# A change to a kernel

A Trainium2 kernel in Tile. Each change is traced through the code before it is run; then its result is given, and at the end why.

## The inputs

From the reference program:

~~~python
D_MODEL = 1024
BATCH = 1
SEQ = 4096
DEPTH = 1
DEC_BATCH = 1
DEC_SEQ = 32
PAST_LEN = 4096
CHUNK = 64
WINDOW = 128
D_MIX = D_MODEL
ATTN_WIDTH = D_MIX // 2
GLA_WIDTH = D_MIX - ATTN_WIDTH
HEAD_DIM = 64
N_HEADS = ATTN_WIDTH // HEAD_DIM
N_KV_HEADS = 2
GQA_GROUP = N_HEADS // N_KV_HEADS
ROT_DIM = HEAD_DIM // 4
ROPE_THETA = 500000.0
GLA_HEADS = 4
GLA_DV = GLA_WIDTH // GLA_HEADS
GLA_DK = GLA_DV // 2
GLA_RANK = 16
GATE_TAU = 16.0
NORM_EPS = 1e-6
IN_SIZES = (N_HEADS * HEAD_DIM, N_KV_HEADS * HEAD_DIM, N_KV_HEADS * HEAD_DIM, ATTN_WIDTH,
            GLA_HEADS * GLA_DK, GLA_HEADS * GLA_DK, GLA_WIDTH, GLA_WIDTH, GLA_RANK)
D_IN = sum(IN_SIZES)
kernel_name = 'hymba_swa_sink_gla_streaming_step'
_drawn_inputs = setup_inputs
def setup_inputs(seed: int = 0) -> dict:
    key = jax.random.key(seed)
    ks = jax.random.split(key, 13)
    nrm = jax.random.normal
    f32 = jnp.float32
    return {
        'x_prompt': nrm(ks[0], (BATCH, SEQ, D_MODEL), f32),
        'x_sample': nrm(ks[1], (DEC_BATCH, DEC_SEQ, D_MODEL), f32),
        'cache_k': nrm(ks[2], (DEPTH, DEC_BATCH, WINDOW, N_KV_HEADS, HEAD_DIM), f32),
        'cache_v': nrm(ks[3], (DEPTH, DEC_BATCH, WINDOW, N_KV_HEADS, HEAD_DIM), f32),
        'state_gla': 0.5 * nrm(ks[4], (DEPTH, DEC_BATCH, GLA_HEADS, GLA_DK, GLA_DV), f32),
        'norm_pre_w': 1.0 + 0.01 * nrm(ks[5], (DEPTH, D_MODEL), f32),
        'w_in': nrm(ks[6], (DEPTH, D_MODEL, D_IN), f32) * (D_MODEL ** -0.5),
        'attn_sinks': 0.5 * nrm(ks[7], (DEPTH, N_HEADS), f32),
        'w_gk_up': nrm(ks[8], (DEPTH, GLA_RANK, GLA_HEADS * GLA_DK), f32) * (GLA_RANK ** -0.5),
        'b_gk': 0.1 * nrm(ks[9], (DEPTH, GLA_HEADS * GLA_DK), f32),
        'gla_norm_w': 1.0 + 0.01 * nrm(ks[10], (DEPTH, GLA_DV), f32),
        'w_out': nrm(ks[11], (DEPTH, D_MIX, D_MODEL), f32) * (D_MIX ** -0.5),
        'norm_post_w': 1.0 + 0.01 * nrm(ks[12], (DEPTH, D_MODEL), f32),
    }
def setup_inputs(seed=0):
    import zlib
    import numpy as np
    out = dict(_drawn_inputs(seed))
    spreads = {}
    factors = {'norm_pre_w': 3.659,
     'attn_sinks': 64.0,
     'gla_norm_w': 38.265,
     'norm_post_w': 46.317,
     'cache_k': 8.0,
     'cache_v': 8.0,
     'state_gla': 3.75}
    for name, (base, spread) in spreads.items():
        noise = np.random.default_rng([zlib.crc32(name.encode()), seed]).standard_normal(out[name].shape)
        drawn = base * np.exp(spread * noise) if base else spread * noise
        out[name] = __import__('jax').numpy.asarray(drawn.astype(out[name].dtype))
    for name, factor in factors.items():
        out[name] = (out[name] * factor).astype(out[name].dtype)
    return out
~~~

## The kernel

This version passes the check below. Parts that the changes do not touch are left out, as marked.

~~~python
from contextlib import ExitStack
import concourse.bass as bass
import concourse.tile as tile
from concourse import mybir
from concourse.masks import make_identity
from concourse._compat import with_exitstack
F32 = mybir.dt.float32
BF16 = mybir.dt.bfloat16
U8 = mybir.dt.uint8
F32R = mybir.dt.float32r
I32 = mybir.dt.int32
AF = mybir.ActivationFunctionType
# ... lines 13 to 15 left out
DRAM = bass.MemoryType.DRAM
P = 128
D = 1024
KC = D // P
SEQ = 4096
NS = 32
TB = 256
EPS = 1e-6
NA = 1280
# ... lines 25 to 53 left out
):
    nc = tc.nc
    T = SEQ + NS
    NBLK = SEQ // TB
    LAST = NBLK - 1
    SB = NBLK // 2
    XB = TB + NS
    GC = 260
    wp = ctx.enter_context(tc.tile_pool(name="wp", bufs=1))
    cp = ctx.enter_context(tc.tile_pool(name="cp", bufs=1))
    xp = ctx.enter_context(tc.tile_pool(name="xp", bufs=16))
    sp = ctx.enter_context(tc.tile_pool(name="sp", bufs=3))
    ep = ctx.enter_context(tc.tile_pool(name="ep", bufs=1))
    dp = ctx.enter_context(tc.tile_pool(name="dp", bufs=1, space=DRAM))
# ... lines 68 to 71 left out
    rs_d = dp.tile([T, 1], F32, name="rs_d")
# ... lines 73 to 77 left out
    xs_d = dp.tile([NBLK * 8, P, 2 * TB], F32, name="xs_d")
    xss_d = dp.tile([8, P, 2 * NS], F32, name="xss_d")
    COMBOS = ("V11", "V12", "S1", "S2", "S3", "V22", "S4")
# ... lines 81 to 90 stand in the diff
        "raw4": k_(10, 11, 18, 12, 0), "T4": k_(13, 1, 2), "c4": k_(3, 4, 7, 9, 14), "xo4": k_(16, 17, 5, 15, 8), "junk": k_(6),
    }
    turn = {}
    def sl(ring, shape, name, dt=F32):
        i = turn[ring] = turn.get(ring, -1) + 1
        slot = RINGS[ring][i % len(RINGS[ring])]
        return wp.tile(shape, dt, name=name, tag=slot)
    def xt(shape, name, dt=F32R):
        return xp.tile(shape, dt, name=name, tag="x")
    def el_tile(i, shape, name, dt=F32):
        return ep.tile(shape, dt, name=name, tag=f"e{i}")
    def w_tile(slot, shape, name):
        return wp.tile(shape, F32R, name=name, tag=f"w{slot}")
    def mm_bank(name):
        return pm.tile([P, 512], F32, name=name, tag="mm")
    def ch_bank(name):
        return pc.tile([P, 512], F32, name=name, tag="ch")
# ... lines 108 to 111 left out
        w_ = sp.tile([P, 4, width], F32, name=f"w_{tag}", tag=f"rw{width}", bufs=2)
# ... lines 113 to 115 left out
        nc.scalar.activation(r0, l, AF.Exp, scale=-0.5)
# ... lines 117 to 120 left out
    def split(hi, lo, src, eng=None):
        nc.scalar.activation(hi, src, AF.Copy)
        (eng or nc.vector).tensor_tensor(lo, src, hi.bitcast(F32), op=ALU.subtract)
    def split_w(hi, lo, st, scale):
        nc.scalar.activation(hi, st, AF.Copy, scale=scale)
        nc.vector.scalar_tensor_tensor(lo, st, scale, hi.bitcast(F32), op0=ALU.mult, op1=ALU.subtract)
    W = {}
    def w_combo(name, k, n):
        base = 8 * COMBOS.index(name) + 2 * k
        W.setdefault(name, [None] * 4)[k] = hl = [w_tile(base + s, [P, n], f"{name}_{k}{'hl'[s]}") for s in range(2)]
        return hl
# ... lines 132 to 134 left out
        for j, o_ in enumerate(outs):
# ... lines 136 to 140 left out
    def stage_a(c, ng, n, ev):
        c["Y"] = [mm_bank("psY")[:, :n] for _ in range(ng)]
        for t_, j in product(c["Y"], "V11", c["A11"], True):
            ev(c, "P1", j)
            yield t_
        c["X"] = [ch_bank("psX")[:, :n] for _ in range(ng)]
        for t_, j in product(c["X"], "V12", c["A12"], True):
            ev(c, "P2", j)
            yield t_
    def stage_b(c, ng, n, ev):
        for t_, j in product(c["Y"], "S2", c["T2"], False):
            ev(c, "P6", j)
            yield t_
        c["Z"] = [ch_bank("psZ")[:, :n] for _ in range(ng)]
        for t_, j in product(c["Z"], "S3", c["T3"], True):
            yield t_
        for t_, j in product(c["Y"], "S1", c["T1"], False):
            ev(c, "P5", j)
            yield t_
    def stage_c(c, ng, n, ev):
        for t_, j in product(c["Y"], "S4", c["A22"], False):
            ev(c, "P3", j)
            yield t_
        for t_, j in product(c["Z"], "V22", c["T4"], False):
            ev(c, "P4", j)
            yield t_
    def combos(q, ring, order):
        (A11, A12), (A21, A22) = q
        out = {}
        sub = lambda a, b, nm: (lambda t_: (nc.vector.tensor_tensor(t_, a, b, op=ALU.subtract), t_)[1])(sl(ring, [P, 4, P], nm))
        t_ = {"A11": A11, "A12": A12, "A22": A22}
        t_["T1"] = sub(A21, A11, "T1")
        t_["T2"] = sub(A22, t_["T1"], "T2")
        t_["T3"] = sub(A22, A21, "T3")
        t_["T4"] = sub(A12, t_["T2"], "T4")
        for nm in order:
            hl = out[nm] = [xt([P, 4, P], nm + s) for s in "hl"]
            split(*hl, t_[nm], nc.gpsimd)
        return out
    ORDER = ("A11", "A12", "T2", "T3", "T1", "A22", "T4")
    def quarter(ring, src, t0):
        st = sl(ring, [P, 4, P], "xq")
# ... lines 183 to 189 left out
        st = sl(ring, [P, KC, NS], "xs")
# ... lines 191 to 193 left out
        d_ = sp.tile([P, 4, NS], F32, name="xd", tag="half", bufs=1)
# ... lines 195 to 197 left out
    def sample_rows(stk, std, ng, n):
        outs = {}
        for c_ in range(2):
            for j in range(ng):
                o_ = outs[c_, j] = mm_bank("pss")[:, :n]
                for k in range(KC):
                    x_ = std[:, k - 4] if c_ and k >= 4 else stk[:, k]
                    name = (("V11", "V12"), ("S1", "V22"))[c_][k // 4]
                    for hl in range(2):
                        nc.tensor.matmul(o_, x_, W[name][k % 4][hl][:, j * n : j * n + n], start=(k == 0 and hl == 0), stop=(k == KC - 1 and hl == 1))
                yield 16 * n / 2.4
        return outs
# ... lines 210 to 249 stand in the diff
            for i, (a, b) in enumerate(((wh, hs[k]), (wh, ls[k]), (wl, hs[k]))):
                nc.tensor.matmul(ps, a, b[:, :n], start=(k == 0 and i == 0), stop=(k == KC - 1 and i == 2))
# ... lines 252 to 263 left out
    def silu_gate(x_, e):
        nc.scalar.activation(e, x_, AF.Exp, scale=-1.0)
        nc.scalar.activation(e, e, AF.Ln, bias=1.0)
# ... lines 267 to 322 stand in the diff
        A11 = quarter("raw1", h0, 0)
        nc.sync.dma_start(npre_sb, npre)
        nc.sync.dma_start(lrs, w_in[:, c0 + 1024 : c0 + 1040].rearrange("(c p) n -> p c n", p=P))
# ... lines 326 to 336 left out
        nc.vector.tensor_tensor(D2, A22, A21, op=ALU.subtract)
        put("A22", A22)
        put("D1", D1)
# ... lines 340 to 348 stand in the diff
        q = [[None, None], [None, None]]
# ... lines 350 to 434 stand in the diff
    def consts():
        ident = cp.tile([P, P], F32, name="ident")
        make_identity(nc, ident)
# ... lines 438 to 448 left out
        for e_ in range(2):
            nc.sync.dma_start(sk[64 * e_ : 64 * e_ + 64], sinks[:, e_ * 4 : e_ * 4 + 4].to_broadcast([64, 4]))
        nsk = cp.tile([P, 4], F32, name="nsk")
        nc.vector.tensor_scalar(nsk, sk, -1.0, None, op0=ALU.mult)
        G.update(ident=ident, gnw=gnw_sb, bgk=bgk_sb, msk=msk, ones=ones_c, sk=sk, nsk=nsk)
    def gla_consts():
        rst = sl("rst", [P, 512], "rst", BF16)
        nc.gpsimd.memset(rst, 1.0)
# ... lines 457 to 470 stand in the diff
            nc.gpsimd.memset(t_, 0.0)
        G["p"] = sl("F", [P, 2, P], "S0p")
        nc.gpsimd.memset(G["p"], 0.0)
    def t_weights(key, slots, cols):
        w = W[key] = [None] * KC
        def part(k):
            st = sl("raw", [P, 512], "wst")
            nc.sync.dma_start(st, w_in[k * P : (k + 1) * P, cols : cols + 512])
            w[k] = [w_tile(s_, [P, 512], f"{key}{k}{'hl'[i]}") for i, s_ in enumerate(slots(k))]
            split_w(w[k][0], w[k][1], st, npre_sb[:, k : k + 1])
        return part
    def weights2():
        g_ = t_weights("ga", lambda k: (2 * k, 2 * k + 1), 768)
        q_ = t_weights("qk", lambda k: (16 + 2 * k, 17 + 2 * k), NA)
        return [lambda k=k: g_(k) for k in range(KC)] + [lambda k=k: q_(k) for k in (4, 5, 6, 7, 0, 1, 2, 3)]
    def load2(blk):
        nt = XB if blk == SB else TB
        t0 = blk * TB
# ... lines 489 to 503 left out
        cs = []
        for key, t0, n in [("p", t0, TB)] + ([("s", SEQ, NS)] if blk == SB else []):
            ntl, pt = max(1, n // P), min(n, P)
            ring = "vg" if key == "p" else "smp"
# ... lines 508 to 514 stand in the diff
                tv, tg = [sl(ring, [P, 2, GC], nm) for nm in ("vf", "xg")]
                if pt < P:
# ... lines 517 to 523 left out
    def decay(c, wait=12500):
        key, n = c["key"], c["n"]
        ntl, pt = max(1, n // P), min(n, P)
        smp = key == "s"
        gt = G["gts"][G["nb"] % 2]
# ... lines 529 to 534 stand in the diff
        nc.scalar.activation(gt[32:48, :n], pt_[:16, :n], AF.Copy)
        nc.vector.tensor_tensor(gt[64:80, :n], pt_[:16, :n], gt[0:16, :n].bitcast(F32), op=ALU.subtract)
        yield 4000
        pu = ch_bank("psu").rearrange("p (c t) -> p c t", t=TB)
        ta, tb = [sp.tile([P, 2, NS], F32, name=nm + "s", tag=nm + "s", bufs=1) if smp else sl("dec", [P, 2, TB], nm) for nm in ("ta", "tb")]
        for j in range(2):
            nc.tensor.matmul(pu[:, j, :n], G["wu"][:, j * P : (j + 1) * P], gt[:, :n], start=True, stop=True)
# ... lines 542 to 544 left out
        nc.scalar.activation(ta, ta, AF.Exp, scale=-1.0)
        nc.scalar.activation(ta, ta, AF.Ln, bias=1.0)
        nc.gpsimd.tensor_tensor(tb, tb, ta, op=ALU.subtract)
        cm = sp.tile([P, 2, 2], F32, name="cm", tag="cm", bufs=2)
        if n == TB:
            nc.vector.tensor_tensor_scan(ta.rearrange("p a t -> p (a t)"), G["rst"], tb.rearrange("p a t -> p (a t)"), 0.0, op0=ALU.mult, op1=ALU.add)
# ... lines 551 to 556 left out
                nc.vector.tensor_tensor_scan(ta[:, j], G["rst"][:, 1 : 1 + n], tb[:, j], 0.0, op0=ALU.mult, op1=ALU.add)
            nc.vector.memset(cm, 0.0)
        fm = sp.tile([P, 2, 2], F32, name="fm", tag="fm", bufs=3)
        nc.scalar.activation(tb, ta, AF.Exp, scale=1.0 / 16)
        nc.scalar.activation(ta, ta, AF.Exp, scale=-1.0 / 16)
        nc.scalar.activation(fm, cm, AF.Exp, scale=1.0 / 16)
        el = sp.tile([P, 2, 2], F32, name="el", tag="el", bufs=3)
        for i in range(ntl):
# ... lines 565 to 572 stand in the diff
        smp = key == "s"
        ntl, pt = max(1, n // P), min(n, P)
        halves = [slice(64 * e_, 64 * e_ + 64) for e_ in range(2)]
        F_ = "smp" if smp else "F"
# ... lines 577 to 579 left out
        def scores(i):
# ... lines 581 to 596 left out
            kn = sl(F_, [P, 256], "kn")
# ... lines 598 to 601 left out
        def outputs(i, at, kn):
            tw = slice(i * P, i * P + pt)
            vf, sg = c["v"][i], c["g"][i]
# ... lines 605 to 611 stand in the diff
            Sn = sl(F_, [P, 2, P], "Sn")
            nc.vector.tensor_tensor(Sn, pu, Sm, op=ALU.add)
# ... lines 614 to 622 left out
            og = sl("smp" if smp else "og", [P, 512], "og")[:pt]
            for e_ in range(2):
                nc.scalar.activation(og.rearrange("p (a b e) -> p b a e", a=2, b=2)[:, e_], po[e_][:pt], AF.Square)
            s4 = sp.tile([P, 4], F32, name="s4", tag="s4", bufs=2)[:pt]
# ... lines 627 to 632 stand in the diff
            return og
        G["ne"] = G.get("ne", 0) + 1
        mx = sp.tile([P, 4, NS], F32, name="mxs", tag="half", bufs=1) if smp else el_tile(G["ne"] % 2, [P, 4, TB], "mxg")
# ... lines 636 to 661 left out
        hs, ls, cs = ld["hs"], ld["ls"], ld["cs"]
# ... lines 663 to 681 left out
            nc.vector.tensor_tensor(xa, src, c["R"].unsqueeze(1).to_broadcast([P, m, n]), op=ALU.mult)
# ... lines 683 to 686 left out
        for key, cc, use in gates + groups if blk == 0 else groups + gates:
# ... lines 688 to 707 left out
    A = dict(kb=None, v=None, open=[])
# ... lines 709 to 723 left out
            wq[k] = [w_tile(b_ + s_, [P, 512], f"aq{k}{'hl'[s_]}") for s_ in range(2)]
# ... lines 725 to 727 left out
        nt = XB if blk == SB else TB
# ... lines 729 to 739 left out
    def proj3(blk, loaded):
        hs, ls = loaded
        last = blk == SB
        cs = [dict(key="p", t0=blk * TB, n=TB, off=0, blk=blk, q=[])]
# ... lines 744 to 753 left out
                c["R"] = sp.tile([P, TB], F32, name="Ra", tag="Rp", bufs=2)
# ... lines 755 to 778 left out
                nc.gpsimd.tensor_copy(kb[:, :P], A["kb"][:, TB : TB + P])
# ... lines 780 to 783 left out
        def use_v(src, c):
            n = c["n"]
            c["vT"] = sp.tile([P, NS], F32, name="vTs", tag="vTs", bufs=1) if n < P else sl("vT", [P, TB], "vT")
            nc.vector.tensor_tensor(c["vT"], src[:, 0], c["R"], op=ALU.mult)
        def use_q(src, c):
            n, m = c["n"], src.shape[1]
            j = c["nq"] = c.get("nq", 0) + m
            if (j - m) % 2 == 0:
                c["q"].append(sl("q", [P, max(1, n // 64), 2, 64], "q"))
                if n < P:
# ... lines 794 to 802 stand in the diff
                    ps = mm_bank("psa")
                    yield from proj_T(ps[:, :XB], lambda k: [t_[:, cc : cc + P] for t_ in w[k]], hs, ls, XB)
                    for c in cs:
                        use(ps[:, c["off"] : c["off"] + c["n"]].unsqueeze(1), c)
            else:
# ... lines 808 to 810 left out
                if pair is kvs:
                    use_v(ps[:, 1:2], cs[0])
# ... lines 813 to 818 stand in the diff
        if blk == LAST:
            launch("p", attn_end())
    PR = 100
    def attn_chain(c):
        key, t0, n, blk, kb = c["key"], c["t0"], c["n"], c["blk"], c["kb"]
        ident, sk = G["ident"], G["sk"]
# ... lines 825 to 833 stand in the diff
        else:
# ... lines 835 to 859 stand in the diff
                return (o_ + P, 64, False, True) if u == 0 else (o_ + P, P, True, False)
            return (o_ + 64 * u, P + tq, True, True)
        def scores(i):
            mx = sp.tile([P, 2, 2, 2], F32, name="mx", tag="mx")
            ll = sp.tile([P, 2, 2, 2], F32, name="ll", tag="ll")
            pss = {}
            for u in range(nu):
                k0, nk, _, _ = parts(i, u)
                for g in range(2):
                    pss[u, g] = ch_bank("pss")[:, :384].rearrange("p (b k) -> p b k", b=2)
                for b in range(2):
                    for g in range(2):
                        r_ = slice(64 * g, 64 * g + 64)
                        nc.tensor.matmul(pss[u, g][:, b, :nk], c["q"][b][r_, 2 * i + u].rearrange("p j t -> p (j t)"), kb[r_, k0 : k0 + nk], start=True, stop=True)
                for g in range(2):
                    nc.vector.tensor_reduce(mx[:, u, g], pss[u, g][:, :, :nk], axis=AX.X, op=ALU.max)
            f_ = lambda t_: t_[:, :nu].rearrange("p u g b -> p u (g b)")
# ... lines 877 to 883 stand in the diff
            if smp:
                for g in range(2):
                    for b in range(2):
                        nc.gpsimd.memset(pps[g][b], 0.0)
            for u in range(nu):
                _, nk, tile_, _ = parts(i, u)
# ... lines 890 to 948 left out
        def finish(i, pT):
            with tc.high_priority(PR):
                values(i, pT)
# ... lines 952 to 958 stand in the diff
                A["open"].pop(0)()
# ... lines 960 to 972 left out
    def attn_end():
        while A["open"]:
# ... lines 975 to 987 stand in the diff
    def load4(blk):
        t0 = blk * TB
# ... lines 990 to 1009 left out
        s2 = sp.tile([P, 2], F32, name="s2", tag="s2", bufs=2)[:pt]
        yw = []
        for g, (ct, sb) in enumerate(cts):
# ... lines 1013 to 1025 left out
        t0 = c["blk"] * TB
# ... lines 1027 to 1036 left out
            nc.vector.tensor_tensor(o_, c["Z"][0], o_, op=ALU.add)
# ... lines 1038 to 1062 left out
    def proj4_s(_, c):
        outs = yield from sample_rows(*OUT["s"], 1, 512)
        cts = []
        for c_ in range(2):
# ... lines 1067 to 1070 left out
        yield from stage_a(c, 1, 512, ev4)
    phases = []
# ... lines 1073 to 1079 stand in the diff
        lanes = {"p": [], "s": [], "d": []}
        due = dict.fromkeys(lanes, 0.0)
        NXT = {}
        def launch(l_, ch):
            if not lanes[l_]:
                due[l_] = now
            lanes[l_].append(ch)
# ... lines 1087 to 1089 left out
        def run_stage(l_):
            want = next(lanes[l_][0], None)
            if want is None:
                lanes[l_].pop(0)
            else:
# ... lines 1095 to 1119 stand in the diff
            steps = 0
            fl = pj(b, cur)
            while True:
# ... lines 1123 to 1128 left out
                    break
                now += want
# ... lines 1131 to 1142 stand in the diff
            now = max(now, due[l_])
            run_stage(l_)
def _consts(np):
    T = SEQ + NS
# ... lines 1147 to 1187 left out
    outs = {
        "y": (SEQ + NS, D),
        "nkp": (P, P),
        "nvp": (P, P),
        "nsp": (P, 2, P),
        "nks": (NS, P),
# ... lines 1194 to 1203 left out
    st = lambda a: a.transpose(1, 0, 2).reshape(1, 1, 4, 64, P)
# ... lines 1205 to 1214 left out
~~~

## The check

Each version is built for the chip and then run in the instruction-level simulator with its race detector on. The run must end, and the outputs must be finite and agree with the reference within bounds. A version can fail by a data race, a semaphore race, a deadlock, NaN or inf, wrong values, a read of memory that it has not written, or a refusal by the build. The simulator fills memory that was never written with NaN and refuses most reads of bytes that still belong to an earlier tile. Tile gives a tile its slot at its first write; tiles of one tag take their slots in the order in which the code first writes them, while other ready work may be reordered; a deadlock over slots is found when the kernel is built.

## Change 1, to the kernel above

~~~diff
--- before.py
+++ after.py
@@ -81,10 +81,10 @@
     w_ = lambda name, *ks: [f"w{8 * COMBOS.index(name) + k}" for k in ks]
     k_ = lambda *ks: [f"k{k}" for k in ks]
     RINGS = {
-        "raw1": k_(*range(6)), "T1": k_(6, 7, 8, 9), "out1": k_(*range(10, 17)), "e1": k_(17, 18), "st1": k_(14, 15, 16, 17),
-        "raw": k_(0, 1, 2, 3), "vg": k_(6, 7, 8, 9, 11, 16, 17) + w_("S3", 3), "dec": k_(12, 13, 14, 15),
-        "qk": k_(4, 5) + w_("S3", 4, 5), "ea": k_(18, 10), "og": w_("S3", 6, 7), "gts": w_("S3", 0), "wu": w_("S3", 1),
-        "rst": w_("S3", 2), "ats": w_("S4", 0, 1), "F": w_("S4", *range(2, 8)), "smp": w_("V22", *range(8)),
+        "raw1": k_(*range(6)), "T1": k_(6, 7, 8, 9), "out1": k_(*range(10, 17)), "gts": k_(17), "wu": k_(18),
+        "raw": k_(0, 1, 2, 3), "vg": k_(6, 7, 8, 9, 11, 16) + w_("S3", 1, 3), "dec": k_(12, 13, 14, 15),
+        "qk": k_(4, 5) + w_("S3", 4, 5), "ea": k_(10) + w_("S3", 0), "og": w_("S3", 6, 7),
+        "rst": w_("S3", 2), "ats": w_("S4", 0, 1), "F": w_("S4", *range(2, 8)), "smp": w_("V22", *range(8)), "pre": w_("V22", 0, 1, 2, 3), "pre2": w_("V22", 4, 5, 6, 7),
         "rs": k_(0, 1, 2, 3), "rows": k_(12, 13), "kb": k_(14, 15, 18), "vT": k_(4, 5), "q": k_(*range(6, 12)),
         "st3": k_(16, 17) + w_("S4", 7), "pp": w_("S3", *range(5)), "pT": w_("S3", 5, 6, 7) + w_("S4", 0, 1, 2),
         "v": w_("S4", 3, 4, 5), "vc": w_("S4", 6), "smp3": w_("V11", *range(7)),
@@ -210,40 +210,18 @@
     def unstack(z, tmp, o_):
         nc.scalar.copy(tmp, o_[NS : 2 * NS])
         nc.vector.tensor_tensor(z, o_[:NS], tmp, op=ALU.add)
-    def weight_parts(ld, sc, ring_of, n):
-        def v(name, k):
-            i, j = int(name[1]), int(name[2])
-            split_w(*w_combo(name, k, n), ld(i, j, k), sc(j, k))
-        def v22s1(k, lo=None):
-            st = ld(2, 2, k)
-            s1 = ld(2, 1, k)
-            nc.vector.tensor_scalar(st, st, sc(2, k), None, op0=ALU.mult)
-            split(*w_combo("V22", k, n), st)
-            nc.vector.scalar_tensor_tensor(s1, s1, sc(1, k), st, op0=ALU.mult, op1=ALU.add)
-            split(*w_combo("S1", k, n), s1, nc.gpsimd)
-        def s2(k):
-            st = ld(2, 2, k)
-            s1 = ld(2, 1, k)
-            v11 = ld(1, 1, k)
-            nc.vector.tensor_scalar(st, st, sc(2, k), None, op0=ALU.mult)
-            nc.vector.scalar_tensor_tensor(st, s1, sc(1, k), st, op0=ALU.mult, op1=ALU.add)
-            nc.vector.tensor_scalar(v11, v11, sc(1, k), None, op0=ALU.mult)
-            nc.vector.tensor_tensor(st, st, v11, op=ALU.subtract)
-            return st, s1, v11
-        def s2_only(k):
-            split(*w_combo("S2", k, n), s2(k)[0], nc.gpsimd)
-        def s34(k, with_s2):
-            st, s1, v11 = s2(k)
-            if with_s2:
-                split(*w_combo("S2", k, n), st, nc.gpsimd)
-            nc.vector.scalar_tensor_tensor(s1, s1, sc(1, k), v11, op0=ALU.mult, op1=ALU.subtract)
-            s3h, s3l = w_combo("S3", k, n)
-            nc.scalar.activation(s3h, s1, AF.Copy, scale=-1.0)
-            nc.vector.scalar_tensor_tensor(s3l, s1, -1.0, s3h.bitcast(F32), op0=ALU.mult, op1=ALU.subtract)
-            v12 = ld(1, 2, k)
-            nc.vector.scalar_tensor_tensor(v12, v12, sc(2, k), st, op0=ALU.mult, op1=ALU.subtract)
-            split(*w_combo("S4", k, n), v12, nc.gpsimd)
-        return v, v22s1, s2_only, s34
+    def w_rest(k, n, raw, sc, dst, eng):
+        v11, v22, n2, v12 = raw
+        nc.vector.scalar_tensor_tensor(n2, v11, sc(1, k), n2, op0=ALU.mult, op1=ALU.subtract)
+        h, l = dst("S2", k)
+        nc.scalar.activation(h, n2, AF.Copy, scale=-1.0)
+        nc.vector.scalar_tensor_tensor(l, n2, -1.0, h.bitcast(F32), op0=ALU.mult, op1=ALU.subtract)
+        yield
+        nc.vector.tensor_tensor(v22, v22, n2, op=ALU.add)
+        split(*dst("S3", k), v22, eng)
+        yield
+        nc.vector.scalar_tensor_tensor(v12, v12, sc(2, k), n2, op0=ALU.mult, op1=ALU.add)
+        split(*dst("S4", k), v12, eng)
     def proj_T(ps, w_of, hs, ls, n):
         for k in range(KC):
             wh, wl = w_of(k)
@@ -267,56 +245,52 @@
         nc.scalar.activation(e, e, AF.Exp, scale=-1.0)
         nc.gpsimd.tensor_tensor(x_, x_, e, op=ALU.mult)
     V1 = {}
-    def row_norms(t0, n):
-        ntl, pt = max(1, n // P), min(n, P)
+    def norm_load(b):
+        t0, n = (SEQ, NS) if b is None else (b * TB, TB)
+        xns = []
+        for i in range(max(1, n // P)):
+            V1["nx"] = V1.get("nx", 0) + 1
+            xns.append(el_tile(V1["nx"] % 2, [P, D], "xn")[: min(n, P)])
+            nc.sync.dma_start(xns[-1], x[t0 + i * P : t0 + i * P + min(n, P)])
+        V1["xn"] = (t0, xns)
+    def norm_make():
+        t0, xns = V1["xn"]
+        ntl, pt = len(xns), xns[0].shape[0]
         ss = sp.tile([P, 2], F32, name="ss", tag="ss", bufs=2)
-        for i in range(ntl):
-            V1["nx"] = V1.get("nx", 0) + 1
-            xn = el_tile(V1["nx"] % 2, [P, D], "xn")
-            nc.sync.dma_start(xn[:pt], x[t0 + i * P : t0 + i * P + pt])
-            nc.scalar.activation(xn[:pt], xn[:pt], AF.Square, accum_out=ss[:pt, i : i + 1])
+        for i, xn in enumerate(xns):
+            nc.scalar.activation(xn, xn, AF.Square, accum_out=ss[:pt, i : i + 1])
         rs = sp.tile([P, 2], F32, name="rs", tag="rs")
         rsqrt_mean(rs[:pt, :ntl], ss[:pt, :ntl], D, 2, "x")
         for i in range(ntl):
             nc.sync.dma_start(rs_d[t0 + i * P : t0 + i * P + pt], rs[:pt, i : i + 1])
-        return rs
     def start1():
         lrs = V1["lrs"] = sp.tile([P, KC, 16], F32, name="lrs", tag="sgs", bufs=1)
         c0 = NA + 512
-        def ld(i, j, k, slot_=None):
+        def ld(i, j, k, slot_):
             kk = k + 4 * (j - 1)
-            st = sl("st1", [P, 2, GC], "wst") if slot_ is None else wp.tile([P, 2, GC], F32, name="wst", tag=slot_)
+            st = wp.tile([P, 2, GC], F32, name="wst", tag=slot_)
             nc.sync.dma_start(st[:, :, :256], w_in[kk * P : kk * P + P, NA + 512 * i : NA + 512 * i + 512].rearrange("p (j n) -> p j n", j=2))
             nc.gpsimd.tensor_copy(st[:, :, 256:], lrs[:, kk, 8 * i - 8 : 8 * i].rearrange("p (j n) -> p j n", j=2))
             return st.rearrange("p j n -> p (j n)")
         sc = lambda j, k: npre_sb[:, k + 4 * j - 4 : k + 4 * j - 3]
         slot = lambda name, k, s_: f"w{8 * COMBOS.index(name) + 2 * k + s_}"
         raws = {}
+        dst = lambda name, k: w_combo(name, k, 2 * GC)
         def std(k):
             sc1, sc2 = sc(1, k), sc(2, k)
             v11 = ld(1, 1, k, slot("S3", k, 1))
             v22 = ld(2, 2, k, slot("S4", k, 0))
             s1 = ld(2, 1, k, slot("S4", k, 1))
-            split_w(*w_combo("V11", k, 2 * GC), v11, sc1)
-            nc.vector.tensor_scalar(v22, v22, sc2, None, op0=ALU.mult)
+            split_w(*dst("V11", k), v11, sc1)
+            nc.scalar.activation(v22, v22, AF.Copy, scale=sc2)
             nc.vector.scalar_tensor_tensor(s1, s1, sc1, v22, op0=ALU.mult, op1=ALU.add)
-            split(*w_combo("V22", k, 2 * GC), v22)
-            split(*w_combo("S1", k, 2 * GC), s1, nc.gpsimd)
+            split(*dst("S1", k), s1)
+            split(*dst("V22", k), v22)
             raws[k] = (v11, v22, s1)
         def v12(k):
-            raws[k] += (ld(1, 2, k),)
-            split_w(*w_combo("V12", k, 2 * GC), raws[k][3], sc(2, k))
-        def rest(k):
-            v11, v22, n2, v12 = raws[k]
-            nc.vector.scalar_tensor_tensor(n2, v11, sc(1, k), n2, op0=ALU.mult, op1=ALU.subtract)
-            h, l = w_combo("S2", k, 2 * GC)
-            nc.scalar.activation(h, n2, AF.Copy, scale=-1.0)
-            nc.vector.scalar_tensor_tensor(l, n2, -1.0, h.bitcast(F32), op0=ALU.mult, op1=ALU.subtract)
-            nc.gpsimd.tensor_tensor(v22, v22, n2, op=ALU.add)
-            split(*w_combo("S3", k, 2 * GC), v22, nc.gpsimd)
-            nc.vector.scalar_tensor_tensor(v12, v12, sc(2, k), n2, op0=ALU.mult, op1=ALU.add)
-            split(*w_combo("S4", k, 2 * GC), v12)
-        V1["rest"] = rest
+            raws[k] += (ld(1, 2, k, slot("S3", k, 0)),)
+            split_w(*dst("V12", k), raws[k][3], sc(2, k))
+        V1["rest"] = lambda k: [None for _ in w_rest(k, 2 * GC, raws[k], sc, dst, None)]
         c = {}
         put = lambda nm, src, eng=None: c.update({nm: (lambda hl: (split(*hl, src, eng or nc.gpsimd), hl)[1])([xt([P, 4, P], nm + s) for s in "hl"])})
         h0, h1 = xT[0:512], xT[512:1024]
@@ -340,9 +314,8 @@
         put("D2", D2)
         for k in range(4):
             v12(k)
-        c["rs"] = row_norms(0, TB)
         V1["s"] = stacks((h0, h1), "raw1", 2)
-        V1["rs_s"] = row_norms(SEQ, NS)
+        c["blk"] = 0
         return c
     def load1(blk):
         t0 = blk * TB
@@ -350,85 +323,98 @@
         for kh in range(2):
             for t in range(2):
                 q[t][kh] = quarter("raw1", xT[512 * kh : 512 * kh + 512], t0 + t * P)
-        c = combos(q, "T1", ORDER)
-        c["rs"] = row_norms(t0, TB)
+        if blk == 1:
+            c = {}
+            for t in range(2):
+                d_ = sl("T1", [P, 4, P], f"D{t}")
+                nc.vector.tensor_tensor(d_, q[t][1], q[t][0], op=ALU.subtract)
+                for nm, s_ in ((f"A{t + 1}1", q[t][0]), (f"A{t + 1}2", q[t][1]), (f"D{t + 1}", d_)):
+                    c[nm] = [xt([P, 4, P], nm + s) for s in "hl"]
+                    split(*c[nm], s_, nc.gpsimd)
+        else:
+            c = combos(q, "T1", ORDER)
         c["blk"] = blk
         return c
     def out1(c, nm, t):
         return c.setdefault("c" + nm, sl("out1", [P, 2, GC], "c" + nm)) if "c" + nm not in c else c["c" + nm]
     def store1(ct, pt, r0, gate):
-        if gate:
-            silu_gate(ct[:pt, :, :256], sl("e1", [P, 2, 256], "esg")[:pt])
         nc.sync.dma_start((gl_d if gate else vl_d)[r0 : r0 + pt], ct[:pt].rearrange("p j n -> p (j n)"))
-        lr = sp.tile([P, 2, 4], F32, name="lr", tag="lr", bufs=4)[:pt]
+        lr = sp.tile([P, 2, 4], F32, name="lr", tag="lr", bufs=2)[:pt]
         nc.gpsimd.tensor_copy(lr, ct[:pt, :, 256:])
         nc.sync.dma_start(lr_d[r0 : r0 + pt, 8 if gate else 0 : 16 if gate else 8], lr.rearrange("p j n -> p (j n)"))
     def ev1(c, what, j):
-        r1, r2 = c["rs"][:, 0:1], c["rs"][:, 1:2]
         t0 = c["blk"] * TB
         if what == "P1":
-            nc.scalar.activation(out1(c, "11", 0)[:, j], c["Y"][j], AF.Copy, scale=r1)
+            nc.scalar.copy(out1(c, "11", 0)[:, j], c["Y"][j])
         elif what == "P2":
             o_ = c["c11"]
-            nc.vector.scalar_tensor_tensor(o_[:, j], c["X"][j], r1, o_[:, j], op0=ALU.mult, op1=ALU.add)
+            nc.vector.tensor_tensor(o_[:, j], c["X"][j], o_[:, j], op=ALU.add)
             if j:
                 store1(o_, P, t0, False)
         elif what == "P6":
-            nc.scalar.activation(out1(c, "21", 0)[:, j], c["Y"][j], AF.Copy, scale=r1)
+            nc.scalar.copy(out1(c, "21", 0)[:, j], c["Y"][j])
         elif what == "P5":
             o_ = out1(c, "22", 1)
-            nc.scalar.activation(o_[:, j], c["Y"][j], AF.Copy, scale=r2)
-            nc.vector.scalar_tensor_tensor(o_[:, j], c["Z"][j], r2, o_[:, j], op0=ALU.mult, op1=ALU.add)
+            nc.scalar.copy(o_[:, j], c["Y"][j])
+            nc.vector.tensor_tensor(o_[:, j], c["Z"][j], o_[:, j], op=ALU.add)
             if j:
                 store1(o_, P, t0 + P, True)
         elif what == "P3":
             o_ = out1(c, "12", 1)
-            nc.scalar.activation(o_[:, j], c["Y"][j], AF.Copy, scale=r2)
+            nc.scalar.copy(o_[:, j], c["Y"][j])
             if j:
                 store1(o_, P, t0 + P, False)
         else:
             o_ = c["c21"]
-            nc.vector.scalar_tensor_tensor(o_[:, j], c["Z"][j], r1, o_[:, j], op0=ALU.mult, op1=ALU.add)
+            nc.vector.tensor_tensor(o_[:, j], c["Z"][j], o_[:, j], op=ALU.add)
             if j:
                 store1(o_, P, t0, True)
+    def plain1(c, order):
+        outs = {}
+        for t, c_, j, k in order:
+            if (t, c_, j) not in outs:
+                outs[t, c_, j] = (mm_bank if (len(outs) // 4) % 2 == 0 else ch_bank)("ps0")[:, :GC]
+            a = c[f"A{t + 1}1" if k < 4 else f"D{t + 1}" if c_ else f"A{t + 1}2"]
+            w = W[(("V11", "V12"), ("S1", "V22"))[c_][k // 4]][k % 4]
+            for i, (s_, hl) in enumerate(((0, 0), (0, 1), (1, 0))):
+                nc.tensor.matmul(outs[t, c_, j], a[s_][:, k % 4], w[hl][:, j * GC : j * GC + GC], start=(k == 0 and i == 0), stop=(k == KC - 1 and i == 2))
+            yield 3 * GC / 2.4
+            if k == KC - 1:
+                o_ = out1(c, f"{c_}{t}", 0)
+                if (j + c_) % 2:
+                    nc.vector.tensor_copy(o_[:, j], outs[t, c_, j])
+                else:
+                    nc.scalar.copy(o_[:, j], outs[t, c_, j])
+                if j:
+                    store1(o_, P, c["blk"] * TB + t * P, c_ == 1)
     def proj1(blk, c):
-        if blk == 0:
-            outs = {(t, c_, j): (mm_bank if t == 0 else ch_bank)("ps0")[:, :GC] for t in range(2) for c_ in range(2) for j in range(2)}
-            for k in range(KC):
-                for t in range(2):
-                    for c_ in range(2):
-                        a = c[f"A{t + 1}1" if k < 4 else f"D{t + 1}" if c_ else f"A{t + 1}2"]
-                        w = W[(("V11", "V12"), ("S1", "V22"))[c_][k // 4]][k % 4]
-                        for i, (s_, hl) in enumerate(((0, 0), (0, 1), (1, 0))):
-                            for j in range(2):
-                                nc.tensor.matmul(outs[t, c_, j], a[s_][:, k % 4], w[hl][:, j * GC : j * GC + GC],
-                                                 start=(k == 0 and i == 0), stop=(k == KC - 1 and i == 2))
-                yield 24 * GC / 2.4
-            for t in range(2):
-                for c_ in range(2):
-                    o_ = sl("out1", [P, 2, GC], "c0")
-                    for j in range(2):
-                        r = c["rs"][:, t : t + 1]
-                        if (j + c_) % 2:
-                            nc.vector.tensor_scalar(o_[:, j], outs[t, c_, j], r, None, op0=ALU.mult)
-                        else:
-                            nc.scalar.activation(o_[:, j], outs[t, c_, j], AF.Copy, scale=r)
-                    store1(o_, P, t * P, c_ == 1)
+        if blk < 2:
+            tcj = [(t, c_, j) for t in range(2) for c_ in range(2) for j in range(2)]
+            if blk:
+                norm_load(None)
+            yield from plain1(c, [q_ + (k,) for k in range(KC) for q_ in tcj] if blk == 0 else [q_ + (k,) for q_ in tcj for k in range(KC)])
+            if blk:
+                norm_make()
+            return
+        norms = {2: [0, 1], LAST: [LAST - 1, LAST]}.get(blk, [blk - 1])
+        norm_load(norms[0])
+        yield from stage_b(c, 2, GC, ev1)
+        if len(norms) > 1:
+            norm_make()
+            norm_load(norms[1])
+        if blk < LAST:
+            yield from stage_a(NXT["c"], 2, GC, ev1)
         else:
-            yield from stage_b(c, 2, GC, ev1)
-            if blk < LAST:
-                yield from stage_a(NXT["c"], 2, GC, ev1)
-            else:
-                gla_consts()
-                launch("d", decay(NXT["c"]["cs"][0], 0))
-            yield from stage_c(c, 2, GC, ev1)
+            gla_consts()
+            launch("d", decay(NXT["c"]["cs"][0], 0))
+        norm_make()
+        yield from stage_c(c, 2, GC, ev1)
     def proj1_s(_, c):
         outs = yield from sample_rows(*V1["s"], 2, GC)
         for c_ in range(2):
             z = sl("out1", [P, 2, GC], "zs")
             for j in range(2):
-                unstack(z[:NS, j], sl("e1", [P, GC], "zt")[:NS], outs[c_, j])
-            nc.vector.tensor_scalar(z[:NS], z[:NS], V1["rs_s"][:NS, 0:1], None, op0=ALU.mult)
+                unstack(z[:NS, j], sl("out1", [P, GC], "zt")[:NS], outs[c_, j])
             store1(z, NS, SEQ, c_ == 1)
         yield from stage_a(c, 2, GC, ev1)
     G = {}
@@ -457,14 +443,15 @@
         nc.gpsimd.memset(rst.rearrange("p (s t) -> p s t", t=64)[:, :, 0:1], 0.0)
         wus = sl("raw", [16, 256], "wus")
         nc.sync.dma_start(wus, wup)
-        wu = sl("wu", [80, 256], "wu", F32R)
+        wu2 = sl("wu", [P, 2, 256], "wu", F32R)
+        wu = wu2[:80, 0]
         nc.gpsimd.memset(wu.bitcast(F32), 0.0)
         nc.scalar.activation(wu[0:16], wus, AF.Copy)
         nc.vector.tensor_tensor(wu[32:48], wus, wu[0:16].bitcast(F32), op=ALU.subtract)
         nc.scalar.activation(wu[64:80], wus, AF.Copy)
         gts = sl("gts", [80, 2, TB], "gts", F32R)
         nc.gpsimd.memset(gts.bitcast(F32), 0.0)
-        G.update(rst=rst, wu=wu, gts=[gts[:, i] for i in range(2)], nb=0, nt=0)
+        G.update(rst=rst, wu=wu, R2=wu2[:, 1].bitcast(F32), gts=[gts[:, i] for i in range(2)], nb=0, nt=0)
     def gla_state():
         ats = G["ats"] = [sl("ats", [P, 2, 2, P], f"ats{i}") for i in range(2)]
         for t_ in ats:
@@ -508,7 +495,9 @@
             c = dict(key=key, t0=t0, n=n, blk=blk, v=[], g=[], gl=[])
             c["R"] = sp.tile([P, n], F32, name="R" + key, tag="R" + key, bufs=2 if key == "p" else 1)
             row_scale(t0, n, c["R"])
+            c["rc"] = sp.tile([P, 2], F32, name="rc", tag="rc", bufs=3)
             for i in range(ntl):
+                nc.sync.dma_start(c["rc"][:pt, i : i + 1], rs_d[t0 + i * P : t0 + i * P + pt])
                 c["gl"].append(sp.tile([P, 16], F32, name="gl", tag="gl", bufs=4)[:pt])
                 nc.sync.dma_start(c["gl"][-1], lr_d[t0 + i * P : t0 + i * P + pt])
             for i in range(ntl):
@@ -529,6 +518,10 @@
         G["nb"] += 1
         yield wait
         pt_ = ch_bank("pgl")
+        nrc = sp.tile([P, 2], F32, name="nrc", tag="nrc", bufs=2)
+        nc.gpsimd.tensor_scalar(nrc[:pt, :ntl], c["rc"][:pt, :ntl], -1.0, None, op0=ALU.mult)
+        for i in range(ntl):
+            nc.gpsimd.tensor_scalar(c["gl"][i], c["gl"][i], c["rc"][:pt, i : i + 1], None, op0=ALU.mult)
         for i in range(ntl):
             nc.tensor.transpose(pt_[:16, i * P : i * P + pt], c["gl"][i], G["ident"][:pt, :pt])
         nc.scalar.activation(gt[0:16, :n], pt_[:16, :n], AF.Copy)
@@ -565,8 +558,18 @@
             nc.vector.tensor_copy(el[:, :, i], tb[:, :, i * P + pt - 1])
         rb = c["R"].unsqueeze(1).to_broadcast([P, 2, n])
         nc.gpsimd.tensor_tensor(tb, tb, rb, op=ALU.mult)
-        nc.gpsimd.tensor_tensor(ta, ta, rb, op=ALU.mult)
+        R2 = G["R2"][:, :n]
+        nc.gpsimd.tensor_tensor(R2, c["R"], c["R"], op=ALU.mult)
+        nc.gpsimd.tensor_tensor(ta, ta, R2.unsqueeze(1).to_broadcast([P, 2, n]), op=ALU.mult)
         c.update(ta=ta, tb=tb, fm=fm, el=el)
+        yield 1500
+        for i in range(ntl):
+            g_ = c["g"][i][:, :, :256]
+            e = sl("ea", [P, 2, 256], "esg")[:pt]
+            nc.scalar.activation(e, g_, AF.Exp, scale=nrc[:pt, i : i + 1])
+            nc.scalar.activation(e, e, AF.Ln, bias=1.0)
+            nc.scalar.activation(e, e, AF.Exp, scale=-1.0)
+            nc.gpsimd.tensor_tensor(g_, g_, e, op=ALU.mult)
     def mix(c):
         key, t0, n, qf, kf, fm, el = [c[k] for k in ("key", "t0", "n", "q", "k", "fm", "el")]
         ident = G["ident"]
@@ -605,7 +608,7 @@
             vh = lambda h: vf[:, h // 2, h % 2 * P : h % 2 * P + P]
             Sm = sl(F_, [P, 2, P], "Sm")
             nc.vector.tensor_tensor(Sm, G[key], fm[:, :, i].unsqueeze(2).to_broadcast([P, 2, P]), op=ALU.mult)
-            pu = ch_bank("pu")[:, :256].rearrange("p (a e) -> p a e", a=2)
+            pu = mm_bank("pu")[:, :256].rearrange("p (a e) -> p a e", a=2)
             for h in range(4):
                 p_, b_ = h // 2, 64 * (h % 2)
                 nc.tensor.matmul(pu[b_ : b_ + 64, p_, :], kn[:, h * 64 : (h + 1) * 64], vh(h), start=True, stop=True)
@@ -627,6 +630,7 @@
             nc.vector.tensor_reduce(s4, og.rearrange("p (h e) -> p h e", h=4), axis=AX.X, op=ALU.add)
             rh = sp.tile([P, 4], F32, name="rh", tag="rh", bufs=2)[:pt]
             rsqrt_mean(rh, s4, P, 4, "h")
+            nc.vector.tensor_scalar(rh, rh, c["rc"][:pt, i : i + 1], None, op0=ALU.mult)
             for h in range(4):
                 nc.vector.scalar_tensor_tensor(og[:, h * P : (h + 1) * P], po[h % 2][:pt, h // 2], rh[:, h : h + 1],
                                                sg[:, h // 2, h % 2 * P : h % 2 * P + P], op0=ALU.mult, op1=ALU.mult)
@@ -794,9 +798,31 @@
                     nc.gpsimd.memset(c["q"][-1], 0.0)
             out = c["q"][-1].rearrange("p s j t -> p j s t")[:, (j - m) % 2 : (j - m) % 2 + m, :, : min(n, 64)]
             rot(out, src, c)
+        def vtransp(c):
+            n, smp = c["n"], c["key"] == "s"
+            ntl, pt = max(1, n // P), min(n, P)
+            pv = mm_bank("pvt").rearrange("p (s c) -> p s c", c=P)
+            for i in range(ntl):
+                nc.tensor.transpose(pv[:pt, i], c["vT"][:, i * P : i * P + pt], G["ident"])
+            fin = smp or blk == LAST
+            if fin:
+                nc.tensor.transpose(pv[:pt, 2], c["kb"][:, P + n - pt : P + n], G["ident"])
+            v = sl("smp3" if smp else "v", [P, 2, P], "v")
+            if smp:
+                nc.gpsimd.memset(v, 0.0)
+            nc.scalar.copy(v[:pt, :ntl], pv[:pt, :ntl])
+            if fin:
+                kn = sp.tile([P, P], F32, name="kno", tag="half", bufs=1)[:pt]
+                nc.scalar.copy(kn, pv[:pt, 2])
+                nc.sync.dma_start(nvs if smp else nvp, v[:pt, ntl - 1])
+                nc.sync.dma_start(nks if smp else nkp, kn)
+            c["v0"], c["v"] = A["v"], [v[:, i] for i in range(ntl)]
+            if not smp:
+                A["v"] = v[:, 1]
         kvs = [("kv", 0, use_k), ("kv", P, use_v)]
         qs = [("aq", j * P, use_q) for j in range(4)]
-        for pair in (kvs, qs[:2], qs[2:]):
+        qs_ = [qs[:2], qs[2:]]
+        for pair in (kvs, *qs_):
             if last:
                 for key, cc, use in pair:
                     w = W[key]
@@ -813,6 +839,9 @@
                     use_k(ps[:, 0:1], cs[0])
                 else:
                     pair[0][2](ps, cs[0])
+            if pair is qs_[0]:
+                for c in cs:
+                    vtransp(c)
         for c in cs:
             c["t"] = now
             launch(c["key"], attn_chain(c))
@@ -825,9 +854,9 @@
         smp = key == "s"
         ntl, nu, pt = max(1, n // P), min(2, (n + 63) // 64), min(n, P)
         tq = min(n, 64)
-        vs = [A["v"]]
+        vs = [c["v0"], *c["v"]]
         if smp:
-            vs = [sl("vc", [P, P], "vc")]
+            vs[0] = sl("vc", [P, P], "vc")
             nc.sync.dma_start(vs[0], cv)
             sgT = sp.tile([P, 4, NS], F32, name="sgs", tag="sgs", bufs=1)
             nc.sync.dma_start(sgT.rearrange("p c t -> p (c t)"), sgs_d)
@@ -835,25 +864,6 @@
             sgT = el_tile(blk % 2, [P, 4, TB], "sgT")
             nc.sync.dma_start(sgT.rearrange("p c t -> p (c t)"), sg_d[blk])
         bank = lambda nm: (ch_bank if OUT["on"] else mm_bank)(nm)
-        def vtransp():
-            pv = bank("pvt").rearrange("p (s c) -> p s c", c=P)
-            for i in range(ntl):
-                nc.tensor.transpose(pv[:pt, i], c["vT"][:, i * P : i * P + pt], ident)
-            fin = smp or blk == LAST
-            if fin:
-                nc.tensor.transpose(pv[:pt, 2], kb[:, P + n - pt : P + n], ident)
-            v = sl("smp3" if smp else "v", [P, 2, P], "v")
-            if smp:
-                nc.gpsimd.memset(v, 0.0)
-            nc.scalar.copy(v[:pt, :ntl], pv[:pt, :ntl])
-            if fin:
-                kn = sp.tile([P, P], F32, name="kno", tag="half", bufs=1)[:pt]
-                nc.scalar.copy(kn, pv[:pt, 2])
-                nc.sync.dma_start(nvs if smp else nvp, v[:pt, ntl - 1])
-                nc.sync.dma_start(nks if smp else nkp, kn)
-            vs.extend(v[:, i] for i in range(ntl))
-            if not smp:
-                A["v"] = v[:, 1]
         def parts(i, u):
             o_ = i * P
             if not smp and blk == 0 and i == 0:
@@ -877,7 +887,7 @@
             skb = sk.unsqueeze(1).to_broadcast([P, nu, 4])
             nb = sp.tile([P, 2, 2, 2], F32, name="nb", tag="nb")
             nc.vector.scalar_tensor_tensor(f_(nb), f_(mx), -0.125, G["nsk"].unsqueeze(1).to_broadcast([P, nu, 4]), op0=ALU.mult, op1=ALU.min)
-            es = sp.tile([P, 2, 2, 2], F32, name="es", tag="es")
+            es = sp.tile([P, 2, 2, 2], F32, name="es", tag="es", bufs=2)
             nc.vector.tensor_tensor(f_(es), skb, f_(nb), op=ALU.add)
             nc.scalar.activation(es[:, :nu], es[:, :nu], AF.Exp)
             pps = [[sl("smp3" if smp else "pp", [P, 2, 192], "pp") for b in range(2)] for g in range(2)]
@@ -952,7 +962,6 @@
             if i == ntl - 1:
                 nc.sync.dma_start(mixa_d[:, t0 : t0 + n].rearrange("(c p) t -> p c t", p=P), sgT[:, :, :n])
         yield max(0.0, c["t"] + 5000 - due[key])
-        vtransp()
         for i in range(ntl):
             late = OUT["on"]
             if late and not smp and len(A["open"]) > 1:
@@ -975,13 +984,43 @@
             yield 2500
             A["open"].pop(0)()
     OUT = dict(on=False)
-    def weights4():
-        def ld(i, j, k):
-            st = sl("st3" if not OUT["on"] else "xo4", [P, 512], "wst")
+    wo_d = dp.tile([len(COMBOS) * 8, P, 512], F32, name="wo_d")
+    def weights4_make(k):
+        done = []
+        def ld(i, j):
+            st = sl("pre", [P, 512], "wst")
             kk = k + 4 * (j - 1)
             nc.sync.dma_start(st, w_out[kk * P : kk * P + P, 512 * (i - 1) : 512 * i])
             return st
-        return weight_parts(ld, lambda j, k: G["gnw"] if j == 2 else G["ones"], None, 512)
+        def flush():
+            for name, hl in done:
+                for s_ in range(2):
+                    nc.sync.dma_start(wo_d[8 * COMBOS.index(name) + 2 * k + s_], hl[s_].bitcast(F32))
+            done.clear()
+        def dst(name, k_):
+            flush()
+            hl = [sl("pre2", [P, 512], "wo", F32R) for _ in range(2)]
+            done.append((name, hl))
+            return hl
+        v11, v22, s1 = ld(1, 1), ld(2, 2), ld(2, 1)
+        split_w(*dst("V11", k), v11, 1.0)
+        nc.scalar.activation(v22, v22, AF.Copy, scale=G["gnw"])
+        yield
+        nc.vector.tensor_tensor(s1, s1, v22, op=ALU.add)
+        split(*dst("S1", k), s1)
+        yield
+        split(*dst("V22", k), v22)
+        yield
+        v12 = ld(1, 2)
+        split_w(*dst("V12", k), v12, G["gnw"])
+        yield
+        yield from w_rest(k, 512, (v11, v22, s1, v12), lambda j, k_: G["gnw"] if j == 2 else 1.0, dst, None)
+        flush()
+    def weights4(name):
+        def part(k):
+            for s_, t_ in enumerate(w_combo(name, k, 512)):
+                nc.sync.dma_start(t_.bitcast(F32), wo_d[8 * COMBOS.index(name) + 2 * k + s_])
+        return [lambda k=k: part(k) for k in range(4)]
     def load_npw():
         npw = OUT["npw"] = el_tile(2, [P, D], "npw")
         nc.sync.dma_start(npw, npost.to_broadcast([P, D]))
@@ -1073,7 +1112,7 @@
     for ld, pj, pj_s in ((load1, proj1, proj1_s), (load2, proj2, None), (load3, proj3, None), (load4, proj4, proj4_s)):
         for b in range(NBLK):
             phases.append((ld, pj, b))
-            if b == 0 and pj_s is not None:
+            if b == (1 if pj is proj1 else 0) and pj_s is not None:
                 phases.append((None, pj_s, None))
     with tc.manual_schedule(engines={mybir.EngineType.PE}):
         now = 0.0
@@ -1095,25 +1134,29 @@
                 due[l_] += want
         NXT["c"] = start1()
         consts()
-        v4, v22s1_4, s2_4, s34_4 = weights4()
         wq_early, w3 = weights3()
         for s_, (ld, pj, b) in enumerate(phases):
             cur = NXT["c"]
             todo, after, per = [], 0, 1
             if (pj, b) == (proj1, 0):
-                todo, after = [lambda k=k: V1["rest"](k) for k in range(4)], 1
+                todo, after = [], 0
+            if (pj, b) == (proj1, 1):
+                todo = [t_ for k in range(4) for t_ in [None] * 7 + [lambda k=k: V1["rest"](k)]]
             if (pj, b) == (proj1, LAST):
                 todo, per = weights2(), 2
+            if pj is proj2 and 2 <= b < 6:
+                gen = weights4_make(b - 2)
+                todo, after = [lambda: next(gen, None)] * 9, 6
             if (pj, b) == (proj2, LAST - 1):
                 todo, after = wq_early, 4
             if (pj, b) == (proj2, LAST):
                 todo, after, per = w3, 8, 2
             if (pj, b) == (proj3, LAST - 1):
-                todo = [lambda k=k, nm=nm: v4(nm, k) for nm in ("V11", "V12") for k in range(4)]
+                todo = weights4("V11") + weights4("V12")
             if (pj, b) == (proj3, LAST):
-                todo, after = [load_npw] + [lambda k=k: s2_4(k) for k in range(4)], 4
+                todo, after = [load_npw] + weights4("S2"), 4
             if (pj, b) == (proj4, 0):
-                todo, per = [lambda k=k: s34_4(k, False) for k in range(4)], 4
+                todo, per = weights4("S3") + weights4("S4"), 4
             if ld is not None:
                 later = [p for p in phases[s_ + 1 :] if p[0] is not None]
                 NXT["c"] = later[0][0](later[0][2]) if later else None
@@ -1131,12 +1174,12 @@
                 steps += 1
                 for _ in range(per if steps > after else 0):
                     if todo and not (OUT["on"] and lanes["p"]):
-                        todo.pop(0)()
+                        (todo.pop(0) or int)()
             while todo:
-                todo.pop(0)()
+                (todo.pop(0) or int)()
             if (pj, b) == (proj3, LAST):
-                for k in range(4):
-                    v22s1_4(k)
+                for part in weights4("S1") + weights4("V22"):
+                    part()
                 OUT["on"] = True
         while any(lanes.values()):
             l_ = min((l_ for l_ in lanes if lanes[l_]), key=lambda l_: due[l_])
~~~

### Trace

1. The diff, in order.
 - RINGS: `gts` moves to k17 and `wu` to k18. `st1` and `e1` go. `vg` gets S3 slot 1 and `ea` gets S3 slot 0. `pre`/`pre2` are added on the V22 slots.
 - `weight_parts` is replaced by the generator `w_rest`, which works on raw tiles in place.
 - `row_norms` is split into `norm_load`/`norm_make` (tags e0/e1, ss, rs; DRAM `rs_d`).
 - `start1`: the raw `v12` goes from `st1` to `slot("S3", k, 0)`. `rest` becomes a drained `w_rest`.
 - `load1`, `ev1`, `plain1`, `proj1`: block 1 is also plain, the evictions are unscaled, and the gate moves out of `store1`. `lr` has bufs 2.
 - `proj1_s`: its temporaries come from `out1`.
 - `gla_consts`, `load2`, `decay`, `mix`: `wu2`, `R2`, `rc`, `nrc`; the silu sits in `decay`; `pu` is in an mm bank.
 - `proj3`, `attn_chain`: `vtransp` is moved; `es` has bufs 2.
 - `weights4_make`/`weights4`: phase 4 weights go through DRAM `wo_d`.
 - Driver: todo lists, and `None` run as `int()`.

2. Row scaling: does dropping r from phase 1 keep the mathematics? Values v and the gate x now arrive unscaled. `ta` is multiplied by R², so each key carries R for itself and R for its value, in the scores and in the state update alike. The gate computes x·sigmoid(r·x), with `scale=nrc` equal to -r, and the missing r enters through `rh * c["rc"]`. The low-rank gate input is scaled by `rc` before its transpose. The algebra balances.

3. Are all the `rs_d` rows written? `proj1` block 1 makes the sample rows. Block 2 makes 0 and 1, block b makes b-1 up to 13, and the last makes 14 and 15. `load2(0)` is traced before the last phase 1 projection, but it reads only block 0's rows, made in block 2. Covered.

4. `plain1`: block 0 opens eight groups before any closes, 4 on mm and 4 on ch, each in a separate bank tile. Block 1 finishes each group over its eight k in turn. `x0·S1 + (x1-x0)·V22` gives `x0·V21 + x1·V22`, so column half 1 is right. `out1` is stored after j = 1. No mixed accumulation is seen.

5. `out1` slots. Blocks 0 and 1 use indices 0 to 7, the sample 8 to 13 (two z and four zt), and block 2's c11 is 14. The last block's c21, c22 and c12 have indices 67, 68 and 69, hence k14, k15 and k16. The decay launched during that projection takes k12 and k13 (`dec`), then k10 and S3 slot 0 (`ea`). No overlap with live outputs arises; S3's products are already issued in `stage_b`.

6. Raw slots against final slots in `start1`. With `slot(name, k, s_)` = `w{8*index + 2*k + s_}` and `w_combo` using `base = 8*index + 2*k`, plus s = 0 for h and 1 for l, the names coincide. COMBOS has S3 at index 4 and S4 at index 6. For k = 0: raw `v11` is in w33, raw `v22` in w48, raw `s1` (later n2) in w49. The changed line `raws[k] += (ld(1, 2, k, slot("S3", k, 0)),)` puts raw `v12` in w32. Pool `wp` has bufs=1, so each tag is one slot.

7. Now `w_rest` for k = 0, reached through `V1["rest"]` at step 8 of block 1. First, n2 = v11·sc - n2, reading w33 and updating w49; that is the last use of `v11`, so w33 can be released. S2 goes to w24 and w25, which nothing raw holds. No obstacle so far.

8. Second part: `nc.vector.tensor_tensor(v22, v22, n2, op=ALU.add)` updates w48, then `split(*dst("S3", k), v22, eng)`. The split's first instruction is `nc.scalar.activation(hi, src, AF.Copy)` with hi = S3 h in w32. Question: is raw `v12` finished there? It is not. The third part, later in the code, runs `scalar_tensor_tensor(v12, v12, sc(2, k), n2, ...)` and then `split(*dst("S4", k), v12, eng)`, which reads `v12` twice. S3 h therefore cannot get w32 until those have run.

9. Could reordering of ready work run the third part first? The in-place update of `v12` needs only n2, so it could go ahead. The S4 split then writes S4 h, in w48. That slot belongs to `v22` until its readers finish, and those are the S3 split: the activation into S3 h, and the subtract, which also reads S3 h. The closed chain is:
 - the S3 h write needs the release of `v12` (w32);
 - the release of `v12` needs the S4 split, whose activation writes S4 h;
 - the S4 h write needs the release of `v22` (w48);
 - the release of `v22` needs the S3 split, whose activation writes S3 h.
 No engine order breaks it, since every link is a slot or data dependency.

10. Does the removed version show the difference? It held raw `v12` in `st1` (k14 to k17), outside S3 and S4. S3 h then found w32 free, `v22` was released after the S3 split, and S4 followed. The new placement is what adds the edge from S3 h back to `v12`. For k = 1, 2, 3 the same pairs are w34/w50, w36/w52 and w38/w54, so all four close.

11. Does the generator form rescue it? The lambda `[None for _ in w_rest(...)]` drains it whole, and the yields do not change the order of the parts. The list order `v11, v22, n2, v12` matches `raws[k]`. No copy of `v12` is taken anywhere in the printed lines.

12. `weights4_make`, same helper: raws come from `pre` (four slots: v11, v22, s1, v12) and halves from `pre2` (four slots, two pairs), disjoint tags. `flush` issues the stores of the earlier pair before the next pair takes its slots. No such loop there.

13. Remaining places. The silu in `decay` comes after a `yield 1500`; whether it is always traced before `mix` reads `c["g"]` depends on left-out lines. `es` with two buffers likewise depends on unseen readers. `R2` has its own half of the `wu2` tile, written by GpSimd before it is read, all in SBUF. `pu` and `pvt` in mm banks are written by TensorE and read by VectorE or ScalarE, as allowed.

14. Weighing: the cycle of step 9 exists on every schedule, in phase 1, and slot allocation meets it while the kernel is built, before any value is computed. The points of step 13 come later. The forecast is a deadlock over slots w32 and w48, found at build.

Verdict before the run: it deadlocks (chance of passing: 3 in 100).

### Result

The version deadlocked.

~~~text
DeadlockException: Deadlock detected!
Tile wst_5906 (needed by I-5907, InstDMACopy from kernel.py::993) is waiting for a slot of tag 'w40' of pool 'wp' (bufs=1); all of that tag's slots are held by V22_0h_123.
Tile wst_5908 (needed by I-5909, InstDMACopy from kernel.py::993) is waiting for a slot of tag 'w41' of pool 'wp' (bufs=1); all of that tag's slots are held by V22_0l_124.
Tile wst_5910 (needed by I-5911, InstDMACopy from kernel.py::993) is waiting for a slot of tag 'w42' of pool 'wp' (bufs=1); all of that tag's slots are held by V22_1h_150.
Tile wst_6014 (needed by I-6015, InstDMACopy from kernel.py::993) is waiting for a slot of tag 'w43' of pool 'wp' (bufs=1); all of that tag's slots are held by V22_1l_151.
Tile xo_18567 (needed by I-18569, InstDMACopy from kernel.py::1048) is waiting for a slot of tag 'k17' of pool 'wp' (bufs=1); all of that tag's slots are held by gts_4813.
Tile S3_0h_626 (needed by I-628, InstActivation from kernel.py::122) is waiting for a slot of tag 'w32' of pool 'wp' (bufs=1); all of that tag's slots are held by wst_224.
Tile S4_0h_631 (needed by I-633, InstActivation from kernel.py::122) is waiting for a slot of tag 'w48' of pool 'wp' (bufs=1); all of that tag's slots are held by wst_107.
Tile S3_1h_668 (needed by I-670, InstActivation from kernel.py::122) is waiting for a slot of tag 'w34' of pool 'wp' (bufs=1); all of that tag's slots are held by wst_231.
Tile S4_1h_673 (needed by I-675, InstActivation from kernel.py::122) is waiting for a slot of tag 'w50' of pool 'wp' (bufs=1); all of that tag's slots are held by wst_134.
Tile S3_2h_713 (needed by I-715, InstActivation from kernel.py::122) is waiting for a slot of tag 'w36' of pool 'wp' (bufs=1); all of that tag's slots are held by wst_238.
Tile S4_2h_718 (needed by I-720, InstActivation from kernel.py::122) is waiting for a slot of tag 'w52' of pool 'wp' (bufs=1); all of that tag's slots are held by wst_157.
[cut]
~~~

## Why change 1 failed

Another version passed the same check. Against the failing version (the hunks that bear on the fault; 7 others are left out):

~~~diff
--- before.py
+++ after.py
@@ -268,7 +268,7 @@
         c0 = NA + 512
         def ld(i, j, k, slot_):
             kk = k + 4 * (j - 1)
-            st = wp.tile([P, 2, GC], F32, name="wst", tag=slot_)
+            st = (ep if slot_[0] == "e" else wp).tile([P, 2, GC], F32, name="wst", tag=slot_)
             nc.sync.dma_start(st[:, :, :256], w_in[kk * P : kk * P + P, NA + 512 * i : NA + 512 * i + 512].rearrange("p (j n) -> p j n", j=2))
             nc.gpsimd.tensor_copy(st[:, :, 256:], lrs[:, kk, 8 * i - 8 : 8 * i].rearrange("p (j n) -> p j n", j=2))
             return st.rearrange("p j n -> p (j n)")
@@ -278,9 +278,9 @@
         dst = lambda name, k: w_combo(name, k, 2 * GC)
         def std(k):
             sc1, sc2 = sc(1, k), sc(2, k)
-            v11 = ld(1, 1, k, slot("S3", k, 1))
-            v22 = ld(2, 2, k, slot("S4", k, 0))
-            s1 = ld(2, 1, k, slot("S4", k, 1))
+            v11 = ld(1, 1, k, slot("S3", k, 0))
+            v22 = ld(2, 2, k, slot("S4", k, 1))
+            s1 = ld(2, 1, k, slot("S4", k, 0))
             split_w(*dst("V11", k), v11, sc1)
             nc.scalar.activation(v22, v22, AF.Copy, scale=sc2)
             nc.vector.scalar_tensor_tensor(s1, s1, sc1, v22, op0=ALU.mult, op1=ALU.add)
@@ -288,7 +288,7 @@
             split(*dst("V22", k), v22)
             raws[k] = (v11, v22, s1)
         def v12(k):
-            raws[k] += (ld(1, 2, k, slot("S3", k, 0)),)
+            raws[k] += (ld(1, 2, k, ("e0", "e1", "k17", "k18")[k]),)
             split_w(*dst("V12", k), raws[k][3], sc(2, k))
         V1["rest"] = lambda k: [None for _ in w_rest(k, 2 * GC, raws[k], sc, dst, None)]
         c = {}
~~~

In `start1`, `raws[k] += (ld(1, 2, k, slot("S3", k, 0)),)` puts raw `v12` in the slot of S3 h, and `v22 = ld(2, 2, k, slot("S4", k, 0))` sits in the slot of S4 h. For k = 0 these are w32 and w48, and `wp` has bufs=1.

In `w_rest`, `split(*dst("S3", k), v22, eng)` writes S3 h while it reads `v22`. Only then does `split(*dst("S4", k), v12, eng)` read `v12` and write S4 h. So S3 h waits for `v12` to be released, that needs the S4 split, S4 h waits for `v22`, and that needs the S3 split.

The message prints both halves: S3_0h waits for w32 held by wst_224, S4_0h for w48 held by wst_107. It prints the same for w34/w50 and w36/w52; k = 3 is beyond the cut. The w40 to w43 and k17 lines are likely consequences.

The deciding rule, from the code and message: a slot with one buffer stays held until the last access to its tile, read or write, is done.

The repair's `("e0", "e1", "k17", "k18")[k]`, with `ep if slot_[0] == "e"`, takes `v12` out of S3, so the S3 split can run and release `v22`. That cures the cycle. The swap of raw slots in `std` looks unnecessary for this cycle: with `v12` elsewhere, the old places also drain in order (not run).

On a chip. The build stops while the instructions are being ordered, so no program exists and nothing reaches a chip.

The trace in hindsight. Steps 8 and 9 decided it, naming the pair the message prints, w32 and w48. Step 10's pairs w34/w50 and w36/w52 are printed too; w38/w54 recounts correctly but lies past the cut.

Recounted: COMBOS indices 4 and 6 give 32 and 48; `out1` indices 67, 68, 69 modulo 7 give k14, k15, k16.

Step 2 (how `ta` enters the keys), step 3 (`row_scale`) and step 13 (`mix` after the silu, readers of `es`) rest partly on left-out lines. The failing run settles none of them. The printed hunks of the passing version do not touch the R² factor, the silu in `decay` or the buffers of `es`, but 7 of its hunks are left out, so what it keeps of these is not shown here.

To carry over. When raw tiles are parked in single-buffer slots of tiles still to be made, list for each output which raw tile holds its slot and which output must be written before that raw tile is released; a loop in that list is a build deadlock.
